# A change to a kernel

A Trainium2 kernel in raw Bass. Each change is traced through the code before it is run; then its result is given, and at the end why.

## The inputs

From the reference program:

~~~python
D_MODEL = 1024
BATCH = 1
SEQ = 256
DEPTH = 2
N_MIXERS = 2
N_CONV_LAYERS = (DEPTH + 1) // 2
N_ATTN_LAYERS = DEPTH // 2
D_FF = 2816
CONV_WIDTH = 3
HEAD_DIM = 64
N_HEADS = D_MODEL // HEAD_DIM
DILATION_GROUPS = ((128, 1), (512, 4), (2048, 16))
N_GROUPS = len(DILATION_GROUPS)
BLOCK = 128
N_BUCKETS = 32
MAX_EXACT = N_BUCKETS // 2
MAX_DISTANCE = 2048
RMS_EPS = 1e-6
NEG_INF = -1e30
DEPTH_2 = 1
RET_HEADS = 4
RET_DK = 128
RET_DV = D_MODEL // RET_HEADS
GDN_HEADS = 4
GDN_DK = 128
GDN_DV = D_MODEL // GDN_HEADS
CHUNK = 64
CONV_K = 4
N_GROUPS_2 = 4
EXPERTS_PER_GROUP = 4
TOP_K = 2
D_FF_EXPERT = 512
ROPE_BASE = 10000.0
NORM_EPS = 1e-6
L2_EPS = 1e-6
N_MOD = 6
RET_QK = RET_HEADS * RET_DK
RET_V = RET_HEADS * RET_DV
GDN_QK = GDN_HEADS * GDN_DK
GDN_V = GDN_HEADS * GDN_DV
IN_WIDTHS = (RET_QK, RET_QK, RET_V, RET_V, GDN_QK, GDN_QK, GDN_V, GDN_V, GDN_HEADS, GDN_HEADS, D_MODEL, D_MODEL)
D_IN = sum(IN_WIDTHS)
F32 = jnp.float32
_drawn_inputs = setup_inputs
def setup_inputs(seed=0):
    out = dict(first_inputs(seed))
    for name, value in second_inputs(seed + 1).items():
        if name != "x":
            out[name + "_2"] = value
    return out
def setup_inputs(seed=0):
    import zlib
    import numpy as np
    out = dict(_drawn_inputs(seed))
    spreads = {}
    factors = {'attn_q_gain': 7.848,
     'attn_k_gain': 7.566,
     'mod_b_2': 4.138,
     'norm_mix_w_2': 8.0,
     'gdn_a_log_2': 4.455,
     'gdn_dt_bias_2': 3.543,
     'gdn_norm_w_2': 8.0,
     'norm_ffn_w_2': 8.0,
     'b_group_2': 8.0,
     'b_router_2': 33.427}
    for name, (base, spread) in spreads.items():
        noise = np.random.default_rng([zlib.crc32(name.encode()), seed]).standard_normal(out[name].shape)
        drawn = base * np.exp(spread * noise) if base else spread * noise
        out[name] = jnp.asarray(drawn.astype(out[name].dtype))
    for name, factor in factors.items():
        out[name] = (out[name] * factor).astype(out[name].dtype)
    return out
~~~

## The kernel

This version passes the check below. Parts that the changes do not touch are left out, as marked.

~~~python
from contextlib import ExitStack
import numpy as np
import concourse.bass as bass
from concourse import mybir
F32 = mybir.dt.float32
F32R = mybir.dt.float32r
U32 = mybir.dt.uint32
ALU = mybir.AluOpType
ACT = mybir.ActivationFunctionType
AX_X = mybir.AxisListType.X
P = 128
T = 256
TT = T // P
D = 1024
KT = D // P
# ... lines 16 to 18 left out
EXPERTS, D_EXP = 16, 512
# ... lines 20 to 37 left out
U0 = {}
_at = 0
for _name, _n in (("ffn0", U_FFN), ("conv", U_CONV), ("conv_out", U_OUT), ("ffn1", U_FFN), ("ffn2", U_FFN),
                  ("att", U_ATT), ("att_out", U_OUT), ("ffn3", U_FFN), ("mix", U_MIX), ("mix_out", U_OUT),
                  ("moe", 3 * N_MOE)):
    U0[_name] = _at
# ... lines 44 to 46 left out
for _name, _n in (("ffn1", 16), ("mix", 16), ("ffn2", 16), ("conv", 24), ("nmix2", 8), ("nffn2", 8), ("c", 8),
# ... lines 48 to 67 left out
def build(nc, a, out):
    with ExitStack() as ctx:
        sems = {}
        ORDER = {
            "start_pool": (("eps_set", 1), ("ones_set", 1), ("zero_set", 1), ("gd_pad", 2), ("gx_zeroed", 2), ("back_ready", 2)),
            "start_scalar": (("first_hi", 1), ("cs_ready", 1)),
            "start_vector": (("first_lo", 1), ("bias_masked", 1)),
            "mix_scalar": (("wab_hi", 1), ("gab_sb", 1), ("gd_abs", 1), ("gd_exp", 2), ("gd_beta", 1), ("gd_tok0", 2), ("gd_sq", 2), ("gd_rms", 1), ("gd_egc", 2),
# ... lines 76 to 82 stand in the diff
            "mix_tensor": (("gab_T", 1), ("gab_mm", 1), ("gd_turned", 2), ("gd_gc", 1), ("gd_gb", 2), ("gd_qk_turned", 1), ("gd_vt0", 1), ("gd_kk", 2), ("gd_qk", 2),
                           ("gd_vt1", 1), ("gd_at", 2), ("ret_turned", 2), ("gd_w", 1), ("ret_score0", 2), ("gd_u", 2), ("ret_score1", 2),
                           ("gd_s", 1), ("gd_out0", 1), ("ret_out0", 1), ("gd_ws", 1), ("gd_out1", 1), ("ret_out1", 1)),
            "landed_a": (("bias_tile0", 256), ("gathered0", 64)),
            "landed_b": (("bias_tile1", 256), ("gathered1", 64)),
            "landed_c": (("wab_in", 16), ("gathered2", 64)),
# ... lines 89 to 105 left out
        def S(name):
            name = COUNTER.get(name, name)
            if name not in sems:
                sems[name] = ctx.enter_context(nc.semaphore(name))
            return sems[name]
# ... lines 111 to 136 left out
        def ffn_memory(sc, tag):
# ... lines 138 to 140 left out
            m["silu"] = [sb(f"{tag}_silu{i}", [P, 512], F32, sc) for i in range(2)]
# ... lines 142 to 189 left out
        with ExitStack() as sc:
# ... lines 191 to 209 left out
            sm = sb("sm", [P, 40, 8], F32, sc)
            wab = sb("wab", [P, KT, 8], F32, sc)
            wab_hi = sb("wab_hi", [P, KT, 8], F32R, sc)
            wab_lo = sb("wab_lo", [P, KT, 8], F32R, sc)
# ... lines 214 to 270 left out
            before = sb("before", [P, TT, EXPERTS], F32, sc)
# ... lines 272 to 307 left out
        def round_ahead(act, first, units=(0, 1)):
            for u in (first + i for i in units):
                round_unit(act, u)
                done.add(("a", u))
        def split_ahead(dve, first, units=(0, 1)):
            for u in (first + i for i in units):
                split_unit(dve, u)
                done.add(("s", u))
        def round_unit(act, u):
            if ("a", u) in done:
                return
            act.wait_ge(S(f"raw_loaded{u % RAW}"), 32 * (u // RAW + 1))
            if u >= SPLIT:
                act.wait_ge(S("pair_used"), u - SPLIT + 1)
            nc.scalar.activation(hi[u % SPLIT][:, :], raw[u % RAW][:, :], ACT.Copy).then_inc(S("hi_ready"), 1)
        def split_unit(dve, u):
            if ("s", u) in done:
                return
            dve.wait_ge(S("hi_ready"), u + 1)
            nc.vector.tensor_tensor(lo[u % RAW][:, :], raw[u % RAW][:, :], hi[u % SPLIT][:, :].bitcast(F32),
                                    ALU.subtract).then_inc(S("lo_ready"), 1)
        HALF = slice(0, UNIT // 2), slice(UNIT // 2, UNIT)
        def round_first_unit(act, half):
            act.wait_ge(S("raw_loaded0" if half else "first_loaded"), 32)
            nc.scalar.activation(hi[0][:, HALF[half]], raw[0][:, HALF[half]], ACT.Copy).then_inc(S("hi_ready" if half else "first_hi"), 1)
# ... lines 333 to 342 left out
        def warm(n, bank):
            for _ in range(n):
# ... lines 345 to 363 left out
        def out_pair(pe, u, parts, turn_first):
# ... lines 365 to 369 left out
            o_hi, o_lo, k0, _ = parts[0]
            out_products(u, o_hi, o_lo, k0, False, False, [(0, 1), (1, 1)]).then_inc(S("pair_used"), 1)
            o_hi, o_lo, k0, _ = parts[1]
# ... lines 373 to 408 left out
        EARLY = {"ffn0": 0, "conv": 1, "ffn1": 2, "ffn2": 3, "ffn3": 4, "mix": 5}
# ... lines 410 to 414 left out
        def early_copy_act(act, stage, tmp, t):
            for i in range(2):
                wait_early(act, stage, t, i)
                nc.scalar.activation(tmp[:, t, i, :], ps[:, 2 * t + i, 0:T], ACT.Copy).then_inc(S("early_copy"), 1)
        def early_turn_pe(pe, stage, tmp):
            pe.wait_ge(S("early_copy"), {"conv": 4, "mix": 8}[stage])
# ... lines 421 to 425 left out
        def wait_early_turned(eng, stage, i):
            eng.wait_ge(S("early_turned"), {"conv": 0, "mix": 2}[stage] + i + 1)
# ... lines 428 to 513 left out
        def border_dve(dve, n, add, scale=None, between=lambda: None):
# ... lines 515 to 528 left out
        def whole_turn_act(act):
            for k in range(KT):
                act.wait_ge(S("turned"), TURN_AT["turned", WHOLE] + 2 * (k // 2) + 2)
                nc.scalar.activation(val[:, k, :], ps[:, k // 2, (k % 2) * T:(k % 2) * T + T], ACT.Copy).then_inc(S("turned_val"), 1)
# ... lines 533 to 590 left out
        def ffn_act(act, f):
            m, last = f.mem, N_FFN - 1
            def first_silu(t):
                for ft in range(2):
                    wait_early(act, f.stage, t, ft)
                    nc.scalar.activation(m["silu"][0][:, piece(t, ft)], ps[:, 2 * t + ft, 0:P], ACT.Silu).then_inc(S("first_silu"), 1)
            def first_hi():
                act.wait_ge(S("first_turned"), f.base // N_FFN + 1)
                nc.scalar.activation(m["h_hi"][0][:, :, :].rearrange("p k t -> p (k t)"), ps[:, 5, :], ACT.Copy).then_inc(S("hid_hi"), 1)
            def lo_half(j, ft):
# ... lines 601 to 603 left out
                nc.scalar.activation(m["sum"][ft][:, :, :], ps[:, GU[ft][0]:GU[ft][1] + 1, T:2 * T], ACT.Copy).then_inc(S("gu_part"), 1)
            def silu(j):
                for ft in range(2):
                    act.wait_ge(S("gu_sum"), 2 * (f.after_prod(j) - 1) + ft + 1)
                    nc.scalar.activation(m["silu"][j % 2][:, ft * T:ft * T + T], m["sum"][ft][:, 0, :], ACT.Silu).then_inc(S("silu_ready"), 1)
            def hidden_hi(j):
# ... lines 610 to 612 left out
                nc.scalar.activation(m["h_hi"][j % 2][:, :, :].rearrange("p k t -> p (k t)"), m["prod"][j % 2][:, :],
                                     ACT.Copy).then_inc(S("hid_hi"), 1)
            round_unit(act, f.ab(1))
            first_silu(0)
            round_unit(act, f.ab(1) + 1)
            first_silu(1)
            round_unit(act, f.out(0))
            first_hi()
            for i in range(2, N_FFN):
                round_unit(act, f.ab(i))
                lo_half(i - 1, 0)
                round_unit(act, f.ab(i) + 1)
                lo_half(i - 1, 1)
                silu(i - 1)
                hidden_hi(i - 1)
                for j in f.outputs_at(i):
                    round_unit(act, f.out(j))
            round_unit(act, f.out(last - 1))
            lo_half(last, 0)
            round_unit(act, f.out(last))
            lo_half(last, 1)
            silu(last)
# ... lines 635 to 637 left out
        def ffn_dve(dve, f, mod_ring=None, mod_part=None, mod_acc=None, mod_n=0):
# ... lines 639 to 701 left out
            split_unit(dve, f.out(last))
# ... lines 703 to 707 left out
        def ffn_pe(pe, f, n, turn_second, turn_first, wait_half=None, bank_free=lambda: None, last_step=lambda: None):
            m = f.mem
            def gate_up(i, ft):
                u = f.ab(i) + ft
                if i == 1:
                    pe.wait_ge(S("first_prod"), 4 * (f.base // N_FFN) + 2 * ft + 2)
                else:
                    pe.wait_ge(S("gu_sum"), 2 * (f.after_prod(i) - 2) + ft + 1)
                pe_wait_unit(pe, u)
                w_hi, w_lo = (x.rearrange("p (k g n) -> p k g n", k=KT, g=2) for x in unit_parts(u))
                for k in range(KT):
                    for g in range(2):
                        nc.tensor.matmul(ps[:, GU[ft][g], :], w_hi[:, k, g, :], xT[:, k, :, :], start=k == 0, stop=False,
                                         skip_group_check=True)
                        last = nc.tensor.matmul(ps[:, GU[ft][g], 0:T], w_lo[:, k, g, :], xT_hi[:, k, :], start=False,
                                                stop=k == KT - 1, skip_group_check=True)
                last.then_inc(S("pair_used"), 1)
# ... lines 725 to 738 left out
            for i in range(1, N_FFN):
                for ft in range(2):
                    gate_up(i, ft)
# ... lines 742 to 747 left out
        LAST_OUT = [U0["ffn0"] + U_FFN - 1, U0["conv_out"] + U_OUT - 1, U0["ffn1"] + U_FFN - 1, U0["ffn2"] + U_FFN - 1,
                    U0["att_out"] + U_OUT - 1, U0["ffn3"] + U_FFN - 1, U0["mix_out"] + U_OUT - 1, U0["moe"] + 3 * N_MOE - 1]
# ... lines 750 to 765 left out
        F3 = Ffn("ffn3", 3, FM3, "mix", mod=3)
# ... lines 767 to 801 left out
        def gates_act(act):
            act.wait_ge(S("gate_sum"), 1)
            for c in range(4):
                nc.scalar.activation(gate_row[:, :, c * 256:c * 256 + 256], ps[:, ACC[c], :].rearrange("p (v n) -> p v n", v=2),
                                     ACT.Copy).then_inc(S("gate_row"), 1)
# ... lines 807 to 821 left out
        def out_act(act, u0):
            for m in range(U_OUT):
                round_unit(act, u0 + m)
        def out_dve(dve, u0):
            for m in range(U_OUT):
                split_unit(dve, u0 + m)
# ... lines 828 to 855 left out
        def conv_act(act):
            def copy(i):
                if i:
                    wait_used(act, U0["conv"] + 3 * i + 1)
                    act.wait_ge(S("conv_v"), i)
                else:
                    wait_early_turned(act, "conv", 1)
                nc.scalar.activation(c_sb[:, :, :].rearrange("p f t -> p (f t)"), ps[:, CB[i][1], :],
                                     ACT.Copy).then_inc(S("conv_c"), 1)
            for i in range(4):
                for part in range(3):
                    round_unit(act, U0["conv"] + 3 * i + part)
# ... lines 868 to 871 left out
                    if i and part == 1:
                        copy(i - 1)
            for m in range(U_OUT):
                round_unit(act, U0["conv_out"] + m)
                if m == 1:
                    copy(3)
            round_ahead(act, U0["ffn1"])
        def conv_dve(dve):
            nc.vector.memset(vpad[:, :, 0:2], 0.0).then_inc(S("conv_pad"), 1)
            dve.wait_ge(S("conv_pad"), 1)
            def mix(i):
# ... lines 883 to 906 left out
            for i in range(4):
                for part in range(3):
                    split_unit(dve, U0["conv"] + 3 * i + part)
                    if i and part == 1:
                        mix(i - 1)
            for m in range(U_OUT):
                split_unit(dve, U0["conv_out"] + m)
                if m == 1:
                    mix(3)
# ... lines 916 to 1056 left out
        def att_act(act, n):
            def post(ch):
                u = U0["att"] + 2 * ch
                wait_used(act, u + 1)
                g, c = ch // 6, ch % 6
                q = qk_index(ch)
                if is_qk(ch) and q >= 2:
                    act.wait_ge(S("qk_norm"), q - 1)
                for t in range(TT):
                    dst = stage[q % 2][:, t, :] if is_qk(ch) else vt[:, g, t, (c - 4) * 512:(c - 4) * 512 + 512]
                    nc.scalar.activation(dst, ps[:, 2 * (ch % 2) + t, :], ACT.Copy).then_inc(S("qkv_copy"), 1)
                if is_qk(ch):
                    act.wait_ge(S("qkv_copy"), 2 * ch + 2)
                    if q:
                        act.wait_ge(S("qk_ss"), q)
                    nc.scalar.activation(sqr[:, :, :], stage[q % 2][:, :, :], ACT.Square).then_inc(S("qk_sq"), 1)
                    act.wait_ge(S("qk_ss"), q + 1)
                    nc.scalar.activation(hrms[:, :], hss[:, :], ACT.Sqrt, bias=eps[:, 0:1], scale=1.0 / DH).then_inc(S("qk_rms"), 1)
            for ch in range(NCH):
                round_unit(act, U0["att"] + 2 * ch)
                round_unit(act, U0["att"] + 2 * ch + 1)
                if ch:
                    post(ch - 1)
# ... lines 1080 to 1087 left out
            post(NCH - 1)
            for s in range(2 * HEADS):
# ... lines 1090 to 1094 left out
                if t == 0:
# ... lines 1096 to 1098 left out
                    nc.scalar.activation(probT[0][:, :], ps[:, 5, :], ACT.Copy).then_inc(S("att_probT0"), 1)
# ... lines 1100 to 1102 left out
        def att_dve(dve, n):
# ... lines 1104 to 1128 left out
            for ch in range(NCH):
                split_unit(dve, U0["att"] + 2 * ch)
                split_unit(dve, U0["att"] + 2 * ch + 1)
# ... lines 1132 to 1194 left out
        def mix_sp(sp):
            src = a["w_in"].rearrange("o (k p) n -> p (o k) n", p=P)
            for m in range(8):
                u = U0["mix"] + m
                load_unit(sp, u, halves_k(u, src[:, :, GQKV + m * 256:GQKV + m * 256 + 256], KT))
            for c, (_, col) in enumerate(CHUNKS):
                for half in range(2):
                    u = U0["mix"] + 8 + 2 * c + half
                    load_unit(sp, u, halves_k(u, src[:, 4 * half:4 * half + 4, col:col + 512], 4))
            out_sp(sp, U0["mix_out"], a["w_out"].rearrange("o k n -> (o k) n"))
        def mix_pool(pool):
# ... lines 1206 to 1209 left out
            pool.dma_start(wab[:, :, :], a["w_in"].rearrange("o (k p) n -> p (o k) n", p=P)[:, :, GA:GA + 8]).then_inc(S("wab_in"), 16)
# ... lines 1211 to 1230 left out
        def mix_u(j):
            return U0["mix"] + 8 + j
        def chunk_half(pe, j, pair):
            c, half, u = j // 2, j % 2, mix_u(j)
# ... lines 1235 to 1251 left out
        def mix_proj_pe(pe, n, turn_second):
            early_units(pe, U0["mix"], n, turn_second)
            gates_pe(pe)
            early_turn_pe(pe, "mix", mix_tmp)
            for m in range(2, 8):
                if m >= CB2:
                    pe.wait_ge(S("gc_copy"), m - CB2 + 1)
                feat_unit(pe, U0["mix"] + m, m % CB2)
                if m == 3:
                    gab_pe(pe)
                if m == 4:
# ... lines 1263 to 1275 stand in the diff
                    gdn_at_pe(pe)
                if 6 <= j <= 11:
                    level_y_pe(pe, j - 5)
# ... lines 1279 to 1284 left out
                if j == 18:
                    ret_out_pe(pe, 1)
# ... lines 1287 to 1292 stand in the diff
                    gdn_qk_t_pe(pe)
                if 6 <= j <= 11:
# ... lines 1295 to 1307 left out
        def mix_out_pe(pe, turn_first):
# ... lines 1309 to 1315 left out
            out_pe(pe, U0["mix_out"], xT_hi, xT_lo, ready, turn_first, then)
        def gab_pe(pe):
            pe.wait_ge(S("wab_lo"), AT["wab_lo"] + 1)
            for k in range(KT):
                last = product(ps[0:8, 6, 0:T], wab_hi[:, k, :], wab_lo[:, k, :], xT_hi[:, k, :], xT_lo[:, k, :], k == 0, k == KT - 1)
# ... lines 1321 to 1326 left out
        def gdn_turn_pe(pe, t):
# ... lines 1328 to 1330 left out
            else:
                pe.wait_ge(S("gd_x"), AT["gd_x"] + 2)
# ... lines 1333 to 1336 left out
        def gdn_gates_pe(pe):
            pe.wait_ge(S("gd_tok0"), AT["gd_tok0"] + 2)
            pe.wait_ge(S("gd_tok1"), AT["gd_tok1"] + 2)
            pe.wait_ge(S("gd_ldb"), AT["gd_ldb"] + 1)
            const_wait(pe)
            for t in range(TT):
                nc.tensor.matmul(ps[:, 6, t * 4:t * 4 + 4], tri[:, :], sm[:, LD, t * 4:t * 4 + 4], start=True, stop=True, skip_group_check=True)
            nc.tensor.matmul(ps[:, 6, 16:20], ones[:, :], sm[:, LD, 0:4], start=True, stop=True, skip_group_check=True).then_inc(S("gd_gc"), 1)
            for t in range(TT):
                heads(lambda hd, c: nc.tensor.matmul(ps[:, 4 + t, c], ldB[:, t, hd, :], tri[:, :], start=True, stop=True,
                                                     skip_group_check=True)).then_inc(S("gd_gb"), 1)
        def gdn_qk_turn_pe(pe):
            pe.wait_ge(S("gd_l2"), AT["gd_l2"] + 2)
            pe.wait_ge(S("gd_gc_copy"), AT["gd_gc_copy"] + 2)
            pe.wait_ge(S("gd_rel"), AT["gd_rel"] + 8)
            for x in range(2):
                for hd in range(RH):
                    for t in range(TT):
                        c = (hd % 2) * T + t * P
                        ins = nc.tensor.transpose(ps[:, 4 + 2 * x + hd // 2, c:c + P], gqk[:, t, x, hd, :], ident[:, :])
            ins.then_inc(S("gd_qk_turned"), 1)
# ... lines 1358 to 1495 left out
        def mix_proj_act(act):
            def copy(m):
                if m < 2:
                    wait_early_turned(act, "mix", m)
                else:
                    wait_used(act, U0["mix"] + m)
                if m >= 2:
                    act.wait_ge(S("gc_conv"), m - 1)
                else:
                    act.wait_ge(S("gd_pad"), AT["gd_pad"] + 2)
                nc.scalar.activation(xpad[m % 2][:, :, GDN_TAPS - 1:T + GDN_TAPS - 1],
                                     ps[:, m % CB2, :].rearrange("p (f t) -> p f t", f=2), ACT.Copy).then_inc(S("gc_copy"), 1)
# ... lines 1508 to 1535 stand in the diff
                if m == 7:
                    gdn_sq_act(act, 0)
            def post(c):
# ... lines 1539 to 1544 left out
                for t in range(TT):
                    if t == 0:
                        act.wait_ge(S("proj_t0"), c + 1)
                    else:
                        wait_used(act, mix_u(2 * c + 1))
# ... lines 1550 to 1552 left out
                        act.wait_ge(S("rope_done"), 4)
                    dst = {"rq": rqk[:, 0, t, :], "rk": rqk[:, 1, t, :], "rv": rv[:, t, hs], "rg": sig[:, t, :],
                           "gz": gg[:, t, hs], "ga": sig[:, t, :], "gb": sig[:, t, :]}[kind[:2]]
# ... lines 1556 to 1562 stand in the diff
                    gdn_sq_act(act, 1)
# ... lines 1564 to 1569 stand in the diff
                    gdn_turned_act(act)
                    gdn_v_act(act)
                if p == 6:
# ... lines 1573 to 1580 stand in the diff
                    ret_copy_act(act, p - 13)
                if p == 14:
                    gdn_w_act(act)
# ... lines 1584 to 1590 left out
                    go_sums_act(act, 0)
                    ret_rms_act(act, 0)
                    go_rms_act(act, 0)
# ... lines 1594 to 1604 stand in the diff
            merged_hi_act(act, 1)
            round_unit(act, U0["mix_out"] + 2)
            round_unit(act, U0["mix_out"] + 3)
        def gdn_act(act):
            const_wait(act)
            act.wait_ge(S("gd_x"), AT["gd_x"] + 2)
# ... lines 1611 to 1615 left out
        def gdn_copy_act(act):
            act.wait_ge(S("gd_turned"), AT["gd_turned"] + 1)
            for x in range(2):
                nc.scalar.activation(flat(gqk[:, 0, x, :, :]), ps[:, 4 + x, :], ACT.Copy).then_inc(S("gd_tok0"), 1)
        def gdn_sq_act(act, t):
            if t:
                act.wait_ge(S("gd_tok1"), AT["gd_tok1"] + 2)
# ... lines 1623 to 1626 left out
        def gdn_rms_act(act):
            act.wait_ge(S("gd_ss"), AT["gd_ss"] + 2)
# ... lines 1629 to 1637 left out
        def gdn_turned_act(act):
            act.wait_ge(S("gd_qk_turned"), AT["gd_qk_turned"] + 1)
            for x in (1, 0):
                for b in range(2):
                    nc.scalar.activation(gT[:, x, 2 * b:2 * b + 2, :].rearrange("p h t -> p (h t)"), ps[:, 4 + 2 * x + b, :],
                                         ACT.Copy).then_inc(S("gd_qkT"), 1)
        def gdn_v_act(act):
            act.wait_ge(S("gd_vt0"), AT["gd_vt0"] + 1)
            for x in range(2):
                nc.scalar.activation(flat(gv[:, 0, 2 * x:2 * x + 2, :]), ps[:, 2 + x, :], ACT.Copy).then_inc(S("gd_vtok0"), 1)
        def gdn_at_act(act):
            for t in range(TT):
                act.wait_ge(S("gd_at"), AT["gd_at"] + t + 1)
                nc.scalar.activation(flat(amatT[:, t, :, :]), ps[:, 4 + t, :], ACT.Copy).then_inc(S("gd_at_copy"), 1)
        def gdn_qk_t_act(act):
            for t in range(TT):
                act.wait_ge(S("gd_qk_t"), t + 1)
                nc.scalar.activation(flat(dec[:, t, :, :]), ps[:, 2 + t, :], ACT.Copy).then_inc(S("gd_qkT2"), 1)
        def level_act(act, lv):
            for t in range(TT):
                act.wait_ge(S("gd_y"), 2 * (lv - 1) + t + 1)
                nc.scalar.activation(flat(ybuf[:, t, :, :]), ps[:, 4 + t, :], ACT.Copy).then_inc(S("gd_y_copy"), 1)
        def gdn_qg_act(act):
            act.wait_ge(S("gd_qg_t"), 1)
            nc.scalar.activation(flat(qgT[:, :, :]), ps[:, 2, :], ACT.Copy).then_inc(S("gd_qg_copy"), 1)
        def gdn_w_act(act):
            act.wait_ge(S("gd_w"), AT["gd_w"] + 1)
            nc.scalar.activation(flat(wT[:, :, :]), ps[:, 4, :], ACT.Copy).then_inc(S("gd_w_copy"), 1)
        def gdn_u_act(act):
            act.wait_ge(S("gd_u"), AT["gd_u"] + 1)
            for b in range(2):
                nc.scalar.activation(flat(u_sb[0][:, 2 * b:2 * b + 2, :]), ps[:, 4 + b, :], ACT.Copy).then_inc(S("gd_u_copy0"), 1)
        def gdn_s_act(act):
            act.wait_ge(S("gd_s"), AT["gd_s"] + 1)
            for b in range(2):
                nc.scalar.activation(flat(s_sb[:, 2 * b:2 * b + 2, :]), ps[:, 4 + b, :], ACT.Copy).then_inc(S("gd_s_copy"), 1)
        def ret_copy_act(act, x):
            act.wait_ge(S("ret_turned"), AT["ret_turned"] + x + 1)
            for b in range(2):
                nc.scalar.activation(qrT[:, x, 2 * b:2 * b + 2, :].rearrange("p h t -> p (h t)"), ps[:, 2 + b, :],
                                     ACT.Copy).then_inc(S("ret_qkT"), 1)
# ... lines 1679 to 1699 left out
        def merged_hi_act(act, hf):
            if hf:
                wait_used(act, mix_u(N_HALF - 1))
            for b in range(2):
                act.wait_ge(S("mo_turned"), 2 * hf + b + 1)
                nc.scalar.activation(xT_hi[:, 4 * hf + 2 * b:4 * hf + 2 * b + 2, :], ps[:, 2 + b, :].rearrange("p (k t) -> p k t", k=2),
                                     ACT.Copy).then_inc(S("mo_hi"), 1)
        def mix_proj_dve(dve):
            def conv(m):
# ... lines 1709 to 1711 left out
                for tap in range(GDN_TAPS):
                    if tap:
                        dve.wait_ge(S("gc_tap"), 6 * m + 2 * tap)
                    for f in range(2):
# ... lines 1716 to 1718 left out
                            ins = nc.vector.tensor_scalar(cacc2[:, f, :], x, w, None, ALU.mult)
                        else:
                            ins = nc.vector.scalar_tensor_tensor(cacc2[:, f, :], x, w, cacc2[:, f, :], ALU.mult, ALU.add)
# ... lines 1722 to 1729 stand in the diff
                if m in (2, 3):
# ... lines 1731 to 1744 stand in the diff
                dst = (gg if kind[:2] == "gb" else gr)[:, :, half * 512:half * 512 + 512]
# ... lines 1746 to 1752 stand in the diff
                if p == 1:
                    gdn_l2_dve(dve)
                if p == 4:
# ... lines 1756 to 1790 left out
                if p == 22:
                    gate(9)
# ... lines 1793 to 1799 stand in the diff
            split_unit(dve, U0["mix_out"] + 1)
            merged_lo_dve(dve, 1)
            split_unit(dve, U0["mix_out"] + 2)
            split_unit(dve, U0["mix_out"] + 3)
        def gdn_dve(dve):
            const_wait(dve)
            dve.wait_ge(S("gab_mm"), AT["gab_mm"] + 1)
            for t in range(TT):
                nc.vector.tensor_tensor(th(GX)[:, t, :], ps[:, 6, T + t * 8:T + t * 8 + 4], row(DTB, 4), ALU.add).then_inc(S("gd_x"), 1)
        def gdn_decay_dve(dve):
            steps = [0]
            def then(ins):
                steps[0] += 1
                ins.then_inc(S("gd_small"), 1)
                dve.wait_ge(S("gd_small"), AT["gd_small"] + steps[0])
            dve.wait_ge(S("gd_exp"), AT["gd_exp"] + 2)
            then(nc.vector.tensor_scalar(row(DEN), row(GEXP), 2.0, None, ALU.add))
            then(nc.vector.reciprocal(row(REC), row(DEN)))
            then(nc.vector.tensor_tensor(row(SFR), row(GEXP), row(REC), ALU.mult))
            then(nc.vector.tensor_tensor(row(SQ), row(SFR), row(SFR), ALU.mult))
            then(nc.vector.tensor_scalar(row(POLY), row(SQ), 1.0 / 17, None, ALU.mult))
            for n in (15, 13, 11, 9, 7, 5, 3):
                then(nc.vector.scalar_tensor_tensor(row(POLY), row(POLY), 1.0 / n, row(SQ), ALU.add, ALU.mult))
            then(nc.vector.scalar_tensor_tensor(row(LNP), row(POLY), 1.0, row(SFR), ALU.add, ALU.mult))
            then(nc.vector.tensor_scalar(row(RELU), row(GX), 0.0, None, ALU.max))
            then(nc.vector.scalar_tensor_tensor(row(SP_), row(LNP), 2.0, row(RELU), ALU.mult, ALU.add))
            for t in range(TT):
                then(nc.vector.scalar_tensor_tensor(th(LD)[:, t, :], th(SP_)[:, t, :], -1.0, row(EA, 4), ALU.mult, ALU.mult))
            nc.vector.tensor_copy(ldB[:, :, :, :].rearrange("p t h n -> p (t h) n"), spread(row(LD), P)).then_inc(S("gd_ldb"), 1)
        def gdn_copy_dve(dve):
            dve.wait_ge(S("gd_turned"), AT["gd_turned"] + 2)
            for x in range(2):
                nc.vector.tensor_copy(flat(gqk[:, 1, x, :, :]), ps[:, 6 + x, :]).then_inc(S("gd_tok1"), 1)
        def gdn_norm_dve(dve):
            for t in range(TT):
                dve.wait_ge(S("gd_sq"), AT["gd_sq"] + t + 1)
                nc.vector.tensor_reduce(sm[:, QSS0 + t, :], (amat, amatT)[t][:, :, :, :].rearrange("p t h n -> p (t h) n"), AX_X,
                                        ALU.add).then_inc(S("gd_ss"), 1)
        def gdn_l2_dve(dve):
            dve.wait_ge(S("gd_rms"), AT["gd_rms"] + 1)
            nc.vector.reciprocal(sm[:, QRSTD0:QRSTD0 + 2, :], sm[:, QRMS0:QRMS0 + 2, :]).then_inc(S("gd_rstd"), 1)
            dve.wait_ge(S("gd_rstd"), AT["gd_rstd"] + 1)
            nc.vector.tensor_scalar(sm[:, QRSTD0:QRSTD0 + 2, 0:4], sm[:, QRSTD0:QRSTD0 + 2, 0:4], DK ** -0.5, None,
                                    ALU.mult).then_inc(S("gd_rstd"), 1)
            dve.wait_ge(S("gd_rstd"), AT["gd_rstd"] + 2)
            dve.wait_ge(S("gd_tok0"), AT["gd_tok0"] + 2)
            dve.wait_ge(S("gd_tok1"), AT["gd_tok1"] + 2)
            for t in range(TT):
                v = gqk[:, t, :, :, :].rearrange("p x h n -> p (x h) n")
                nc.vector.tensor_tensor(v, v, spread(sm[:, QRSTD0 + t, :], DK), ALU.mult).then_inc(S("gd_l2"), 1)
# ... lines 1850 to 1982 left out
        N_POS = EXPERTS
# ... lines 1984 to 1986 left out
        RANK = {n: FIRST_RANK[KINDS[n]] + KINDS[1:n].count(KINDS[n]) for n in range(1, N_POS)}
        KEPT, LAST = N_POS - 2, N_POS - 1
# ... lines 1989 to 1996 left out
        SEQUENCE = (up(0) + down(0) + triple(1) + triple(4) + triple(7) + up(10) + up(11) + down(10) + up(12) + down(11) + up(13) + down(12)
# ... lines 1998 to 2001 left out
        LAST_UNIT = U0["moe"] + len(SEQUENCE) - 1
        GUU = {n: [UNIT_OF[n, "g", i] for i in range(4)] for n in range(N_POS)}
        DNU = {n: [UNIT_OF[n, "d", i] for i in range(2)] for n in range(N_POS)}
        BLOCKS, WIDTH, N_BLOCKS = {0: (0, 1)}, {0: P, 1: P}, 2
        for _n in sorted(range(1, N_POS), key=lambda n: GUU[n][3]):
            BLOCKS[_n] = ()
            for _w in WIDTHS[KINDS[_n]]:
                BLOCKS[_n] += (N_BLOCKS,)
                WIDTH[N_BLOCKS] = _w
                N_BLOCKS += 1
# ... lines 2012 to 2014 left out
        for _n in range(1, N_POS):
# ... lines 2016 to 2027 left out
        LIGHTS = [b for b in range(2, N_BLOCKS) if light(b)]
# ... lines 2029 to 2033 left out
        for _n in range(1, N_POS):
# ... lines 2035 to 2045 left out
        X_AFTER, _at = {}, LAST_UNIT
# ... lines 2047 to 2054 left out
        SINGLE_PAIR = {n: n % 2 for n in range(10, N_POS)}
        GU_PAIR, Y_PAIR = {0: 0, 1: 1}, {0: 0, 1: 2}
        for _n in range(1, N_POS):
# ... lines 2058 to 2075 left out
        TURN_AFTER, TURN_IN = {}, {}
# ... lines 2077 to 2084 left out
        def sum_due(n):
            return GUU[n][3] + 3
        def light_gate_due(n):
            return min(GUU[n][3] + 4, LAST_UNIT)
        INNER_DUE = {b: u + 3 for u, b in TURN_AFTER.items()}
        INNER_DUE.update({b: u + 3 for u, b in TURN_IN.items()})
# ... lines 2091 to 2093 left out
        for _n in sorted((n for n in range(1, N_POS) if n not in (KEPT, LAST)), key=y_due):
# ... lines 2095 to 2151 left out
        def moe_pool(pool):
# ... lines 2153 to 2190 left out
            for u in range(FIRST_ROUTED, LAST_UNIT + 1):
# ... lines 2192 to 2247 left out
        def router_act(act):
            act.wait_ge(S("router_const"), 80)
            nc.scalar.activation(rw_hi[:, :, :], rw[:, :, :], ACT.Copy).then_inc(S("rw_hi"), 1)
        def moe_act(act):
            u0 = U0["moe"]
            def token_rows(t):
                act.wait_ge(S("x_back0"), AT[f"x_back{t}"] + 1)
                for c in range(2):
                    nc.scalar.activation(xtok[:, t, c * 512:c * 512 + 512], ps[:, 6 + c, :], ACT.Copy).then_inc(S("xtok0"), 1)
            def silu(n):
                for b in BLOCKS[n]:
                    if light(b):
                        continue
                    if n == 0 and b == 0:
                        act.wait_ge(S("dense_up"), AT["dense_up"] + 1)
                    else:
                        wait_used(act, GUU[n][3])
                    if b >= 2:
                        act.wait_ge(S("e_turned"), b - 1)
                    nc.scalar.activation(prod[b % 2][:, :], ps[:, gu_bank(b), :], ACT.Silu).then_inc(S("e_silu"), 1)
                    if n == 0:
                        yield
            def lower_half(n):
                for b in BLOCKS[n]:
                    if light(b):
                        wait_used(act, GUU[n][3])
                        if LIGHTS.index(b):
                            act.wait_ge(S("e_prod"), LIGHTS[LIGHTS.index(b) - 1] + 1)
                        nc.scalar.activation(halves[0:H, :, :], ps[H:P, gu_bank(b):gu_bank(b) + 2, :], ACT.Copy).then_inc(S("e_lower"), 1)
            def light_silu(n):
                for b in BLOCKS[n]:
                    if light(b):
                        act.wait_ge(S("e_sum"), LIGHTS.index(b) + 1)
                        act.wait_ge(S("e_turned"), b - 1)
                        nc.scalar.activation(prod[b % 2][0:H, :], halves[0:H, 0, :], ACT.Silu).then_inc(S("e_silu"), 1)
            def inner_hi(b):
                act.wait_ge(S("e_turned"), b + 1)
                if b >= 6:
                    wait_used(act, DNU[POSITION[b - 4]][1])
                elif b >= 4:
                    wait_used(act, DNU[0][1])
                nc.scalar.activation(inner(0, b), turned_inner(b), ACT.Copy).then_inc(S("e_hi"), 1)
            def y_copy(b):
# ... lines 2291 to 2294 left out
                if light(b):
                    nc.scalar.activation(ysb[i % YS][0:H, :].rearrange("p (c n) -> p c n", c=2), ps[H:P, y_bank(b):y_bank(b) + 2, :],
                                         ACT.Copy).then_inc(S("y_lower"), 1)
                    return
                for c in range(2):
                    nc.scalar.activation(ysb[i % YS][:, c * 512:c * 512 + 512], ps[:, y_bank(b) + c, :], ACT.Copy).then_inc(S("y_copied"), 1)
            def x_hi(q):
                act.wait_ge(S("x_parted"), q + 1)
                dst, src = x_part(q, 0)
                nc.scalar.activation(dst, src, ACT.Copy).then_inc(S("x_part_hi"), 1)
            def dense_copy(t):
                if t:
                    wait_used(act, DNU[0][1])
                else:
                    act.wait_ge(S("dense_y"), AT["dense_y"] + 1)
# ... lines 2310 to 2331 stand in the diff
            token_rows(0)
            act.wait_ge(S("rt_sx"), AT["rt_sx"] + 1)
            nc.scalar.activation(R("se", 4), R("sx", 4), ACT.Exp).then_inc(S("rt_exp1"), 1)
            round_unit(act, u0 + 3)
            token_rows(1)
            round_unit(act, u0 + 4)
            round_unit(act, u0 + 5)
            dense_silu = silu(0)
            next(dense_silu)
            inner_hi(0)
            round_unit(act, FIRST_ROUTED)
            next(dense_silu)
            inner_hi(1)
            round_unit(act, FIRST_ROUTED + 1)
            dense_copy(0)
            for u in range(FIRST_ROUTED + 2, LAST_UNIT + 1):
# ... lines 2348 to 2354 stand in the diff
            for c in range(2):
                nc.scalar.activation(kept_hi[:, c * 512:c * 512 + 512], ps[:, y_bank(BLOCKS[KEPT][0]) + c, :], ACT.Copy).then_inc(S("kept_hi"), 1)
            wait_used(act, DNU[LAST][1])
            for c in range(2):
                nc.scalar.activation(last_hi[:, c * 512:c * 512 + 512], ps[:, y_bank(BLOCKS[LAST][0]) + c, :], ACT.Copy).then_inc(S("last_hi"), 1)
# ... lines 2360 to 2363 left out
        def moe_dve(dve):
# ... lines 2365 to 2376 left out
            split_unit(dve, u0 + 2)
# ... lines 2378 to 2392 left out
                then(nc.vector.tensor_reduce(R2("sm", 4)[:, t, :], epick[:, t, :, :].rearrange("p g e -> p e g"), AX_X, ALU.add))
# ... lines 2394 to 2409 left out
            split_unit(dve, u0 + 3)
# ... lines 2411 to 2447 left out
            def sum_halves(n):
                for b in BLOCKS[n]:
                    if light(b):
                        dve.wait_ge(S("e_lower"), LIGHTS.index(b) + 1)
                        nc.vector.tensor_tensor(halves[0:H, :, :], ps[0:H, gu_bank(b):gu_bank(b) + 2, :], halves[0:H, :, :],
                                                ALU.add).then_inc(S("e_sum"), 1)
            def light_gate(n):
                for b in BLOCKS[n]:
                    if light(b):
                        dve.wait_ge(S("e_silu"), b + 1)
                        dve.wait_ge(S("e_sum"), LIGHTS.index(b) + 1)
                        wait_weight(dve, b)
                        nc.vector.scalar_tensor_tensor(prod[b % 2][0:H, :], prod[b % 2][0:H, :], slot_column(b, 2),
                                                       halves[0:H, 1, :], ALU.mult, ALU.mult).then_inc(S("e_prod"), 1)
# ... lines 2462 to 2470 left out
            def gate_up(n):
                for b in BLOCKS[n]:
                    if not light(b):
                        wait_weight(dve, b)
                        gated(b, slot_column(b, 2))
            def inner_lo(b):
                dve.wait_ge(S("e_hi"), b + 1)
                nc.vector.tensor_tensor(inner(1, b), turned_inner(b),
                                        inner(0, b).bitcast(F32), ALU.subtract).then_inc(S("e_lo"), 1)
# ... lines 2480 to 2483 left out
            def add_dense(t):
                dve.wait_ge(S("dacc"), AT["dacc"] + 2 * t + 2)
# ... lines 2486 to 2506 stand in the diff
            ins.then_inc(S("info_ready"), 1)
            split_unit(dve, u0 + 4)
            inner_lo(0)
# ... lines 2510 to 2514 left out
            split_unit(dve, u0 + 5)
            gated(1, R("dw", 1)[:, 1:2])
            split_unit(dve, FIRST_ROUTED)
            inner_lo(1)
# ... lines 2519 to 2525 stand in the diff
            due(LAST_UNIT + 1)
            due(LAST_UNIT + 2)
# ... lines 2528 to 2589 left out
        def moe_pe(pe, n0, turn_second):
# ... lines 2591 to 2757 left out
            pe.wait_ge(S("e_lo"), N_BLOCKS)
# ... lines 2759 to 2766 left out
        def _(sp):
# ... lines 2768 to 2787 left out
        def _(pool):
# ... lines 2789 to 2798 left out
        GAIN = {0: gain("ffn1"), 1: gain("mix"), 2: gain("ffn2"), 3: gain("ffn1", 1), 4: gain("mix", 1), 6: gain("ffn2", 1)}
        @block.scalar
        def _(act):
# ... lines 2802 to 2841 left out
        def _(dve):
# ... lines 2843 to 2874 left out
            border_dve(dve, 8, add_gated(dve, U0["mix_out"] + 3, 0, gv_flat, 0))
# ... lines 2876 to 2884 left out
        def _(pe):
# ... lines 2886 to 2982 left out
~~~

## The check

Each version is built for the chip and then run in the instruction-level simulator with its race detector on. The run must end, and the outputs must be finite and agree with the reference within bounds. A version can fail by a data race, a semaphore race, a deadlock, NaN or inf, wrong values, a read of memory that it has not written, or a refusal by the build. The simulator fills memory that was never written with NaN and refuses most reads of bytes that still belong to an earlier tile.

## Change 1, to the kernel above

~~~diff
--- before.py
+++ after.py
@@ -76,7 +76,7 @@
                            ("gd_decay", 2), ("gd_qkT", 4), ("gd_vtok0", 2), ("gd_at_copy", 2), ("ret_qkT", 4), ("gd_w_copy", 1),
                            ("gd_u_copy0", 2), ("gd_s_copy", 2), ("ret_ss0", 4), ("go_ss0", 4), ("ret_rms0", 1), ("go_rms0", 1),
                            ("ret_ss1", 4), ("go_ss1", 4), ("ret_rms1", 1), ("go_rms1", 1)),
-            "mix_vector": (("wab_lo", 1), ("gd_x", 2), ("gd_small", 17), ("gd_ldb", 1), ("gd_tok1", 2), ("gd_ss", 2), ("gd_rstd", 2), ("gd_l2", 2),
+            "mix_vector": (("wab_lo", 1), ("gd_x", 2), ("gd_tok1", 2), ("gd_small", 17), ("gd_ldb", 1), ("gd_ss", 2), ("gd_rstd", 2), ("gd_l2", 2),
                            ("gd_gc_copy", 2), ("gd_gld", 1), ("gd_rel", 8), ("gd_mask", 2), ("gd_a", 8), ("gd_off0", 2), ("gd_vtok1", 2),
                            ("gd_off1", 2), ("gd_u_copy1", 2), ("ret_dec0", 4), ("ret_dec1", 4), ("gd_vnew", 2), ("ret_rstd0", 1),
                            ("ret_y0", 4), ("go_rstd0", 1), ("go_y0", 4), ("ret_rstd1", 1), ("ret_y1", 4), ("go_rstd1", 1), ("go_y1", 4)),
@@ -1263,13 +1263,11 @@
                     gab_turn_pe(pe)
                 if m in (5, 6):
                     gdn_turn_pe(pe, m - 5)
-                if m == 7:
-                    gdn_gates_pe(pe)
             pe.wait_ge(S("gc_copy"), 6)
             for j in range(N_HALF):
                 chunk_half(pe, j, 0)
-                if j == 2:
-                    gdn_qk_turn_pe(pe)
+                if j == 0:
+                    gdn_gates_pe(pe)
                 if j == 3:
                     gdn_scores_pe(pe)
                 if j == 4:
@@ -1287,6 +1285,8 @@
                 if j == 23:
                     merged_turn_pe(pe, 0)
                 chunk_half(pe, j, 1)
+                if j == 2:
+                    gdn_qk_turn_pe(pe)
                 if j in (2, 3):
                     gdn_v_turn_pe(pe, j - 2)
                 if j == 5:
@@ -1508,28 +1508,30 @@
             def silu(m):
                 act.wait_ge(S("gc_conv"), m + 1)
                 nc.scalar.activation(cfeat[:, 2 * m:2 * m + 2, :], cacc2[:, :, :], ACT.Silu).then_inc(S("gc_silu"), 1)
-            for m in range(8):
+            for m in range(3):
                 round_unit(act, U0["mix"] + m)
+            for m in range(2, 8):
+                if m != 6:
+                    round_unit(act, U0["mix"] + m + 1)
                 if m == 2:
                     early_copy_act(act, "mix", mix_tmp, 0)
                     early_copy_act(act, "mix", mix_tmp, 1)
                     gates_act(act)
                     copy(0)
                 if m == 3:
+                    act.wait_ge(S("wab_in"), 16)
+                    nc.scalar.activation(wab_hi[:, :, :], wab[:, :, :], ACT.Copy).then_inc(S("wab_hi"), 1)
                     silu(0)
                 if m == 4:
                     silu(1)
                 if m >= 4:
                     silu(m - 2)
-                if m >= 2:
-                    copy(m - 1)
-                if m == 2:
-                    act.wait_ge(S("wab_in"), 16)
-                    nc.scalar.activation(wab_hi[:, :, :], wab[:, :, :], ACT.Copy).then_inc(S("wab_hi"), 1)
+                copy(m - 1)
                 if m == 4:
                     act.wait_ge(S("gab_T"), AT["gab_T"] + 1)
                     nc.scalar.activation(gab, ps[0:8, 6, 0:T], ACT.Copy).then_inc(S("gab_sb"), 1)
                 if m == 5:
+                    round_unit(act, U0["mix"] + 7)
                     gdn_act(act)
                 if m == 6:
                     gdn_copy_act(act)
@@ -1556,7 +1558,9 @@
                     func = {"rg": ACT.Silu, "gz": ACT.Silu, "ga": ACT.Sigmoid, "gb": ACT.Sigmoid}.get(kind[:2], ACT.Copy)
                     nc.scalar.activation(dst, ps[:, t, :], func).then_inc(S("proj_copy"), 1)
             for p in range(N_HALF):
-                round_unit(act, mix_u(p))
+                if p == 3:
+                    post(0)
+                round_unit(act, mix_u(p + 1))
                 if p == 0:
                     silu(6)
                     copy(7)
@@ -1564,6 +1568,10 @@
                 if p == 1:
                     silu(7)
                     gdn_rms_act(act)
+                if 8 <= p <= 13:
+                    level_act(act, p - 7)
+                if p >= 5 and p % 2:
+                    post((p - 3) // 2)
                 if p == 3:
                     gdn_decay_act(act)
                 if p == 4:
@@ -1573,8 +1581,6 @@
                     gdn_at_act(act)
                 if p == 7:
                     gdn_qk_t_act(act)
-                if 8 <= p <= 13:
-                    level_act(act, p - 7)
                 if p == 9:
                     gdn_qg_act(act)
                 if p in (13, 14):
@@ -1594,11 +1600,9 @@
                 if p == 20:
                     ret_sums_act(act, 1)
                     go_sums_act(act, 1)
+                if p == 21:
                     ret_rms_act(act, 1)
                     go_rms_act(act, 1)
-                if p >= 3 and p % 2:
-                    post((p - 3) // 2)
-            round_unit(act, U0["mix_out"])
             merged_hi_act(act, 0)
             post(len(CHUNKS) - 1)
             round_unit(act, U0["mix_out"] + 1)
@@ -1722,8 +1726,10 @@
                         if tap < GDN_TAPS - 1:
                             ins.then_inc(S("gc_tap"), 1)
                 ins.then_inc(S("gc_conv"), 1)
-            for m in range(8):
+            for m in range(3):
                 split_unit(dve, U0["mix"] + m)
+            for m in range(2, 8):
+                split_unit(dve, U0["mix"] + m + 1)
                 if m == 3:
                     dve.wait_ge(S("wab_hi"), AT["wab_hi"] + 1)
                     nc.vector.tensor_tensor(wab_lo[:, :, :], wab[:, :, :], wab_hi[:, :, :].bitcast(F32), ALU.subtract).then_inc(S("wab_lo"), 1)
@@ -1731,14 +1737,13 @@
                     conv(m - 2)
                 if m == 4:
                     conv(2)
+                if m == 5:
+                    gdn_dve(dve)
                 if m >= 4:
                     conv(m - 1)
-                if m == 5:
-                    gdn_dve(dve)
-                if m == 6:
-                    gdn_decay_dve(dve)
                 if m == 7:
                     gdn_copy_dve(dve)
+                    gdn_decay_dve(dve)
             def gate(c):
                 kind = CHUNKS[c][0]
                 half = int(kind[2])
@@ -1746,7 +1751,7 @@
                 dve.wait_ge(S("proj_copy"), 2 * c + 2)
                 nc.vector.tensor_tensor(dst, dst, sig[:, :, :], ALU.mult).then_inc(S("sig_used"), 1)
             for p in range(N_HALF):
-                split_unit(dve, mix_u(p))
+                split_unit(dve, mix_u(p + 1))
                 if p == 0:
                     conv(7)
                     gdn_norm_dve(dve)
@@ -1793,7 +1798,6 @@
                 if p == 23:
                     gate(10)
                     merge(dve, 0)
-            split_unit(dve, U0["mix_out"])
             merged_lo_dve(dve, 0)
             gate(11)
             merge(dve, 1)
@@ -2310,22 +2314,25 @@
                 for c in range(2):
                     nc.scalar.activation(dacc[:, t, c * 512:c * 512 + 512], ps[:, y_bank(t) + c, :], ACT.Copy).then_inc(S("dacc"), 1)
             def due(u):
-                for n in range(1, N_POS):
-                    if sum_due(n) == u:
-                        for _ in silu(n):
-                            pass
-                        lower_half(n)
-                    if light_gate_due(n) == u:
-                        light_silu(n)
-                for b in range(2, N_BLOCKS):
-                    if INNER_DUE[b] == u:
-                        inner_hi(b)
                 for b in Y_ORDER:
                     if y_due(POSITION[b]) == u:
                         y_copy(b)
                 for q in range(len(XPARTS)):
                     if X_AFTER[q] + 4 == u:
                         x_hi(q)
+                if u <= LAST_UNIT:
+                    round_unit(act, u)
+                for n in range(1, N_POS):
+                    if sum_due(n) == u:
+                        for _ in silu(n):
+                            pass
+                        lower_half(n)
+                for n in range(1, N_POS):
+                    if light_gate_due(n) == u:
+                        light_silu(n)
+                for b in range(2, N_BLOCKS):
+                    if INNER_DUE[b] == u:
+                        inner_hi(b)
             round_unit(act, u0 + 2)
             act.wait_ge(S("rt_gx"), AT["rt_gx"] + 1)
             nc.scalar.activation(R("ge", 4), R("gx", 4), ACT.Exp).then_inc(S("rt_exp0"), 1)
@@ -2348,7 +2355,6 @@
                 if u == FIRST_ROUTED + 3:
                     dense_copy(1)
                 due(u)
-                round_unit(act, u)
             due(LAST_UNIT + 1)
             due(LAST_UNIT + 2)
             wait_used(act, DNU[KEPT][1])
@@ -2486,21 +2492,24 @@
                 then(nc.vector.tensor_tensor(dacc[:, t, :], dacc[:, t, :], gate_row[:, 1, :], ALU.mult))
                 then(nc.vector.tensor_tensor(h[:, t, :], h[:, t, :], dacc[:, t, :], ALU.add))
             def due(u):
-                for n in range(1, N_POS):
-                    if sum_due(n) == u:
-                        gate_up(n)
-                        sum_halves(n)
-                    if light_gate_due(n) == u:
-                        light_gate(n)
-                for b in range(2, N_BLOCKS):
-                    if INNER_DUE[b] == u:
-                        inner_lo(b)
                 for b in Y_ORDER:
                     if light(b) and y_due(POSITION[b]) == u:
                         y_sum(b)
                 for q in range(len(XPARTS)):
                     if X_AFTER[q] + 4 == u:
                         x_lo(q)
+                for n in range(1, N_POS):
+                    if sum_due(n) == u:
+                        gate_up(n)
+                        sum_halves(n)
+                for n in range(1, N_POS):
+                    if light_gate_due(n) == u:
+                        light_gate(n)
+                for b in range(2, N_BLOCKS):
+                    if INNER_DUE[b] == u:
+                        inner_lo(b)
+                if u <= LAST_UNIT:
+                    split_unit(dve, u)
             gated(0, R("dw", 1)[:, 0:1])
             for q in range(4):
                 ins = nc.vector.tensor_scalar(in_slot[:, q, :], slot_no[:, :], slot_f[:, q:q + 1], None, ALU.is_equal)
@@ -2519,7 +2528,6 @@
             split_unit(dve, FIRST_ROUTED + 1)
             for u in range(FIRST_ROUTED + 2, LAST_UNIT + 1):
                 due(u)
-                split_unit(dve, u)
                 for t in range(TT):
                     if u == GUU[HEAVY[1]][1 + t]:
                         add_dense(t)
~~~

### Trace

1. The hunks, in order.
 - ORDER, `mix_vector`: `gd_tok1` (2) moves ahead of `gd_small` (17) and `gd_ldb`.
 - PE mix: `gdn_gates_pe` (PSUM banks 4, 5, 6) moves from m == 7 to j == 0 between the pairs. `gdn_qk_turn_pe` (banks 4 to 7) moves after `chunk_half(2, 1)`.
 - ACT projections: units 0 to 2 are rounded first, then unit m+1 at step m, with unit 7 at m == 5. `wab_hi` moves to m == 3.
 - ACT p loop: rounds `mix_u(p + 1)`, `post` and `level_act` move earlier, and rms(1) moves to p == 21. The separate round of `mix_out` is gone.
 - DVE mix: splits run one unit ahead. `gdn_dve` goes before `conv(4)`, and decay goes after `gdn_copy_dve` at m == 7. The separate split of `mix_out` is gone.
 - MoE `due` on ACT and DVE: y and x work comes first. The ACT round comes before the silus, the DVE split comes last.

2. Unit order. `hi_ready` and `lo_ready` are counted by unit, so rounds must stay in sequence. ACT: 0, 1, 2; m=2 gives 3, m=3 gives 4, m=4 gives 5, m=5 gives 6 and 7, m=6 nothing, m=7 gives 8 = `mix_u(0)`. Then p=0 gives `mix_u(1)` and p=23 gives `mix_u(24)` = mix+32. `load_unit` fills 8 + 24 units before `out_sp`, so this is `mix_out`+0, and +1, +2, +3 follow. DVE: 0, 1, 2, then 3 to 8, then `mix_u(1)` to `mix_u(24)`. None is skipped or doubled.

3. Does a deeper lead deadlock on `act.wait_ge(S("pair_used"), u - SPLIT + 1)`? SPLIT is left out. At p=5 ACT rounds `mix_u(6)` before `post(1)`. With SPLIT 2 this needs `mix_u(4)` used, whose chunk rewrites banks 0 and 1, which `post(1)` still has to read: a cycle. The unchanged MoE lines bear on the value. ACT rounds FIRST_ROUTED before the second `next(dense_silu)` and `inner_hi(1)`. With six dense units, SPLIT 2 would need the first down unit used. That unit must multiply both token tiles, the second of which needs `inner_hi(1)`, so the passing code would hang. SPLIT is therefore at least 3. With 3, p=5 waits only for `mix_u(3)`, which needs `post(0)`, issued at p=3 ahead of its round. This closes on that reading.

4. Projection steps with SPLIT 3.
 - m=2: round 3 needs unit 0 used, then the early copies, `copy(0)`, `copy(1)`.
 - m=3: round 4 needs unit 1; then `wab_hi`. DVE waits for it after split 4, then writes `wab_lo`, which `gab_pe` takes after unit 3.
 - m=4: `silu(1)`, `silu(2)`, `copy(3)`, `gab_sb`. DVE runs `conv(2)`, `conv(3)`, and `conv(3)` feeds `silu(3)` at m=5.
 - m=5: round 6, `silu(3)`, `copy(4)`, then round 7, needing unit 4 used. PE has passed it before `gab_turn_pe`. `gdn_act` waits for `gd_x`, given by `gdn_dve`, which waits only for `gab_mm`.
 - m=7: round 8 needs unit 5. PE passes `gdn_turn_pe(0)` with `silu(3)` already issued.
 No backward wait appears.

5. Counter order. DVE now issues `wab_lo`, `gd_x`, `gd_tok1` (m=7), 17 `gd_small`, `gd_ldb`, then `gd_ss` at p=0. The new ORDER lists the same. The 17 are 5 + 7 + 3 + 2. PE issues `gd_turned`, then `gd_gc`, `gd_gb` at j=0, `gd_qk_turned` and `gd_vt0` at j=2 after pair 1, `gd_kk` and `gd_qk` at j=3, `gd_vt1` after pair 1. This matches `mix_tensor`. ACT's `ret_ss1`, `go_ss1`, `ret_rms1`, `go_rms1` keep their order across p=20 and p=21.

6. Do the moved gates overwrite live PSUM? Banks 4 and 5 hold turned data until `gd_tok0` + 2, and banks 6 and 7 until `gd_tok1` + 2. `gdn_gates_pe` waits for both, and for `gd_ldb` before reading `sm` and `ldB`. Decay follows the copy on DVE and needs only `gd_exp` and its own steps, so PE is released. The Trainium skill's PSUM page asks for guarding by bank and quadrant; these waits cover every old reader of those banks. `gdn_qk_turn_pe` still waits for `gd_gc_copy` and `gd_rel` + 8 before rewriting them.

7. Does PE at j wait for something now behind used(`mix_u(j)`)? ACT step p starts after used(`mix_u(p-2)`).
 - `gdn_turned_act` at p=4 needs `mix_u(2)` used. The turn was moved after `chunk_half(2, 1)`, which fits.
 - `level_act` at p waits for `level_y_pe` of j = p-2, issued before pair 1 of that j. The second PE level part stands after pair 1, so its need for the copy does not block used.
 - p=8 waits for `mix_u(6)`, where level 1 is made; p=13 for `mix_u(11)`, level 6.
 - p=20: `ret_out_pe(1)` at j=18 precedes used(`mix_u(18)`).
 - p=23: round of `mix_u(24)` needs `mix_u(21)`; then `post(10)`, DVE `gate(10)` and `merge(0)` feed `merged_turn_pe(0)` at j=23 before pair 1. `post(11)` comes after. No cycle.
 Most DVE steps for p=4 to p=21 are left out.

8. rms(1) now follows `post(9)`. Can `post(9)` wait for a gate behind DVE's wait for rms(1)? `gate(9)` is at p=22; `gate(8)` and the DVE rstd position are left out. If the even spacing holds, `gate(8)` stands at p=20. The printed lines show no cycle here, though this spot stays open.

9. MoE. At u = `GUU[n][3] + 3`, the round needs used(u-3) = `GUU[n][3]`, which the silu itself waits for. `INNER_DUE` is the turn's unit + 3, and used of that unit does not need that block's inner result if its down unit comes later. At light gate due, the round needs `GUU[n][3] + 1`; the lower half and `e_sum` belong to the previous step. DVE's split(u) is last as before, and split(u-3) is long done. `x_hi` at `X_AFTER + 4` asks for nothing past unit u-4. At u > LAST_UNIT the guard stops the round and split, and the last ones, at LAST_UNIT, stay inside `due`. Splitting the loops changes `e_silu` order only if a sum and a light gate of different experts share u. Four unbroken up units per expert would keep them apart; the clamp's case is handled by doing silu first.

10. Do lo buffers get rewritten under PE? `split_unit` waits for `hi_ready` of u, and the round of u waited for used(u - SPLIT). That protection is per unit and does not change with the lead.

11. Weighing. No certain fault shows. The riskiest access is the hi slot rewritten one step earlier at p=5, before `post(1)`; it closes through `u - SPLIT + 1` with SPLIT at least 3. The residual risk is a deadlock through left-out DVE steps or the rms(1) move. The moved qk turn, the early `post(0)` and the reordered ORDER agree with the new lead. The forecast is a pass, with deadlock as the main alternative.

Verdict before the run: it passes the check (chance of passing: 78 in 100).

### Result

The version passed the check. It also gave the right result on a Trainium2 chip.

## Why change 1 passed

A near version failed with a data race:

~~~text
RaceCondition: Single-core race (core 0)
READ(sm) without proper synchronization with prior op WRITE(sm) which is DVE instruction #973, but this READ is only synchronized with DVE instructions through #971.
Prior Instruction I-6220 : DVE TensorScalarPtr wait:S[mix_scalar]>=5 out=[dt.float32@sm_set+128:[[320, 128], [1, 8]]] in=[dt.float32@sm_set+120:[[320, 128], [1, 8]], 2] op0=AluOpType.add reverse0=False op1=AluOpType.bypass reverse1=False apply_transpose=False is_tensor_scalar_addr=False is_scalar_tensor_tensor=False is_tensor_tensor_scan=False negate_second_output=False  update:S[mix_vector]++1
[cut]
~~~

From that version to this one:

~~~diff
--- before.py
+++ after.py
@@ -77,5 +77,5 @@
                            ("gd_u_copy0", 2), ("gd_s_copy", 2), ("ret_ss0", 4), ("go_ss0", 4), ("ret_rms0", 1), ("go_rms0", 1),
                            ("ret_ss1", 4), ("go_ss1", 4), ("ret_rms1", 1), ("go_rms1", 1)),
-            "mix_vector": (("wab_lo", 1), ("gd_x", 2), ("gd_small", 17), ("gd_ldb", 1), ("gd_tok1", 2), ("gd_ss", 2), ("gd_rstd", 2), ("gd_l2", 2),
+            "mix_vector": (("wab_lo", 1), ("gd_x", 2), ("gd_tok1", 2), ("gd_small", 17), ("gd_ldb", 1), ("gd_ss", 2), ("gd_rstd", 2), ("gd_l2", 2),
                            ("gd_gc_copy", 2), ("gd_gld", 1), ("gd_rel", 8), ("gd_mask", 2), ("gd_a", 8), ("gd_off0", 2), ("gd_vtok1", 2),
                            ("gd_off1", 2), ("gd_u_copy1", 2), ("ret_dec0", 4), ("ret_dec1", 4), ("gd_vnew", 2), ("ret_rstd0", 1),
~~~

The place most easily broken is the link between the `ORDER` table and DVE's issue order. The names in one row share a semaphore, and `AT[...]` is the count reached before each name, taken from the table. The change puts `gdn_copy_dve(dve)` ahead of `gdn_decay_dve(dve)` at `m == 7`, so the two `gd_tok1` increments now come before the 17 of `gd_small`. The new row, with `("gd_tok1", 2), ("gd_small", 17)`, says the same.

The near version keeps the old row. There `AT["gd_small"]` is 1 + 2 = 3, while `mix_vector` already stands at 5 after the copies. The wait after the first `then(...)` asks for 4 and passes before that write finishes. The message shows this: the write of `sm` is the add of 2 into `row(DEN)`, DVE #973, and the read is ordered only through #971, two short, the size of `gd_tok1`. The reader is likely `reciprocal(row(REC), row(DEN))`.

With the new row the base is 5 and the wait asks for 6. Before the change, decay ran at `m == 6` and the copy at `m == 7`, so the old row was true. The deciding rule comes from the code and the message; the Trainium skill's VectorE page adds that DRAIN does not make a same-engine read-after-write safe.

The trace in hindsight. The forecast was right. Step 5 decided it: it listed DVE's increments in issue order, recounted 5 + 7 + 3 + 2 = 17, and matched them to the new row, which is exactly what the near version lacks. It did not say what the old row would do, and step 11 ranked the `hi` slot above it. Step 4 says that `gdn_dve` waits only for `gab_mm`, and the code also has `const_wait(dve)` ahead of that wait; the pass shows that this did no harm. Step 3's SPLIT of at least 3 is an inference over left-out lines, and steps 4, 7 and 9 build on it; step 8 left the place of `gate(8)` open, and step 9's four unbroken up units are a guess. The pass settles the doubt in step 8 and the deadlock doubt in step 11 for this build, without printing SPLIT.

To carry over. When two groups of instructions that increment one shared semaphore swap places on an engine, and waits take their base from a declared order, recount the bases against the new issue order, same-engine waits included.
